# A change to a kernel

A Trainium2 kernel in Tile. Each change is traced through the code before it is run; then its result is given, and at the end why.

## The inputs

From the reference program:

~~~python
D_MODEL = 1024
BATCH = 1
SEQ = 256
DEPTH = 2
N_MIXERS = 2
N_A_LAYERS = (DEPTH + N_MIXERS - 1) // N_MIXERS
N_B_LAYERS = DEPTH // N_MIXERS
D_FF = 4 * D_MODEL
RMS_EPS = 1e-6
ROPE_THETA = 10000.0
N_MOD = 6
D_RNN = 1280
LRU_BLOCKS = 5
LRU_BLOCK = D_RNN // LRU_BLOCKS
CONV_WIDTH = 4
LRU_C = 8.0
N_HEADS = 16
HEAD_DIM = D_MODEL // N_HEADS
KV_DIM = HEAD_DIM
IDX_HEADS = 8
IDX_DIM = 64
TOPK_MAX = 256
Q_BLOCK = 128
B_WIDTHS = (N_HEADS * HEAD_DIM, KV_DIM, KV_DIM, IDX_HEADS * IDX_DIM, IDX_DIM, IDX_HEADS)
B_IN = sum(B_WIDTHS)
B_SPLITS = tuple(int(v) for v in np.cumsum(B_WIDTHS)[:-1])
GRID_W = 64
NA_HEADS = 8
NA_HEAD_DIM = 64
NA_WIN_ROWS = 8
NA_WIN_COLS = 16
NA_WIDTH = NA_HEADS * NA_HEAD_DIM
MLA_HEADS = 8
MLA_Q_RANK = 384
MLA_KV_RANK = 256
MLA_NOPE_DIM = 64
MLA_ROPE_DIM = 32
MLA_V_DIM = 64
MLA_WIDTH = MLA_HEADS * MLA_V_DIM
ROPE_BASE = 10000.0
N_EXPERTS = 16
EC_CAPACITY = 2
EXPERT_FF = 1024
PLE_DIM = 256
IN_COLS = sum(IN_SPLITS)
def setup_inputs(seed=0):
    out = dict(first_inputs(seed))
    for name, value in second_inputs(seed + 1).items():
        if name != "x":
            out[name + "_2"] = value
    return out
def setup_inputs(seed=0):
    import zlib
    import numpy as np
    out = dict(_drawn_inputs(seed))
    spreads = {}
    factors = {'norm_mix_g': 2.783,
     'norm_ffn_g': 2.921,
     'a_conv_b': 3.345,
     'a_gate_r_b': 8.0,
     'a_gate_i_b': 7.833,
     'b_q_norm_g': 8.0,
     'b_k_norm_g': 8.0,
     'norm_mix_2': 7.951,
     'na_rpb_2': 8.0,
     'mla_q_norm_2': 8.0,
     'mla_kv_norm_2': 8.0,
     'norm_moe_2': 7.766,
     'norm_ple_2': 8.0,
     'norm_final_2': 5.653}
    for name, (base, spread) in spreads.items():
        noise = np.random.default_rng([zlib.crc32(name.encode()), seed]).standard_normal(out[name].shape)
        drawn = base * np.exp(spread * noise) if base else spread * noise
        out[name] = __import__('jax').numpy.asarray(drawn.astype(out[name].dtype))
    for name, factor in factors.items():
        out[name] = (out[name] * factor).astype(out[name].dtype)
    return out
~~~

## The kernel

This version passes the check below. Parts that the changes do not touch are left out, as marked.

~~~python
from contextlib import ExitStack
import numpy as np
import concourse.bass as bass
import concourse.tile as tile
from concourse import mybir
from concourse._compat import with_exitstack
F32 = mybir.dt.float32
F32R = mybir.dt.float32r
AF = mybir.ActivationFunctionType
ALU = mybir.AluOpType
AX = mybir.AxisListType
PSUM = bass.MemoryType.PSUM
D = 1024
T = 256
# ... lines 15 to 66 left out
def _layout(inp):
# ... lines 68 to 109 left out
    ci = np.clip(c2[None] - cq[:, None] + 15, 0, 30)
    rl = np.arange(2)
    e = np.arange(6)
    ri = (e[None] - 2) - rl[:, None] + 7
    z = a["na_rpb_2"][:, :, ri][..., ci]
    z = np.where(inside, z, np.float32(NEG))
# ... lines 116 to 120 left out
    o["norm_final"] = np.broadcast_to(a["norm_final_2"][None], (128, D))
    return {k: np.ascontiguousarray(v) for k, v in o.items()}
# ... lines 123 to 162 left out
def body(ctx: ExitStack, tc, A, out, dbg=None):
    nc = tc.nc
    ve, sc, gp, pe = nc.vector, nc.scalar, nc.gpsimd, nc.tensor
    ctx.enter_context(tc.manual_schedule())
    fix = ctx.enter_context(tc.tile_pool(name="fix", bufs=1))
# ... lines 168 to 172 left out
    act = [fix.tile([128, 8, T], F32R, name=f"act{i}") for i in range(2)]
    act2 = [fix.tile([128, 8, T], F32R, name=f"act2{i}") for i in range(2)]
# ... lines 175 to 177 left out
    modc = fix.tile([128, 2, 48], F32, name="modc")
    condR = fix.tile([128, NK, 32], F32, name="condR")
    sml = fix.tile([128, 512], F32, name="sml")
    selT = fix.tile([128, T], F32, name="selT")
    ones_row = fix.tile([16, T], F32, name="ones_row")
    gp.memset(ones_row, 1.0)
# ... lines 184 to 198 left out
    def mark(nm):
        MARKS.append((nm, counted["n"]))
    def tmp():
        return tmpp.tile([128, 512], F32, name="tmp")
# ... lines 203 to 205 left out
    def psA():
        return psp.tile([128, 512], F32, name="psA")
    def psW():
        return psp.tile([128, 512], F32, name="psW")
# ... lines 210 to 212 left out
    def VC(name, i=0, n=None):
        o, w = COLS[name]
        return col[:, o + i:o + (w if n is None else i + n)]
    ident = C("ident")
    plan = []
    def load(key, *parts):
        plan.append((key, parts))
    def load_cols(key, src, c0, n):
# ... lines 221 to 229 stand in the diff
    def load_ffn(l):
        for j in range(16):
# ... lines 232 to 244 stand in the diff
    load_cols(("bin", 0), A["b_w_in"], 0, 200)
    for i in range(3):
        load_k512(("bin", 1 + i), A["b_w_in"], 200 + 512 * i)
    load_ada(1, 1)
    for i in range(4):
        load_rows(("bout", i), A["b_w_out"], 2 * i, 2)
    load_ada(1, 2)
    load_ffn(1)
    for l in range(2):
        w = A["w_in_2"][l]
        for i in range(4):
            load_cols(("naqk", l, i), w, 256 * i, 256)
        load_k512(("nav", l), w, 1024)
        for i, n in enumerate((256, 256, 160)):
            load_cols(("lat", l, i), w, 1536 + 256 * i, n)
        for i, n in enumerate((512, 256)):
            load(("wq", l, i), (V3(3, n), A["mla_wq_up_2"][l][:, 512 * i:512 * i + n].rearrange("(k p) n -> p k n", p=128)))
        load_rows(("wkv", l), A["mla_wkv_up_2"][l], 0, 2)
        for i in range(8):
            load_cols(("gate", l, i), w, 2208 + 256 * i, 256)
        for nm in ("na", "mla"):
            for i in range(2):
                load((nm + "o", l, i), (V3(4, 512), A[f"w_{nm}_o_2"][l][:, 512 * i:512 * i + 512]
                                        .rearrange("(k p) n -> p k n", p=128)))
        for i in range(4):
            load_rows(("wout", l, i), A["w_out_2"][l], 2 * i, 2)
        for e in range(16):
            if e == 12:
                load_rows(("plew", l), A["ple_w_2"][l], 0, 2)
            for nm in ("1", "3", "2"):
                for i in range(4):
                    load_rows(("moe" + nm, l, e, i), A[f"moe_w{nm}_2"][l, e], 2 * i, 2)
        for i in range(4):
            load_rows(("pleg", l, i), A["ple_gate_w_2"][l], 2 * i, 2)
    sc.dma_start(out=col, in_=A["cols"])
    sc.dma_start(out=con, in_=A["consts"])
    gp.dma_start(out=xt, in_=A["x"].rearrange("(t p) d -> p t d", p=128))
# ... lines 282 to 289 left out
    def pieces_cols(key):
        for f in range(2):
            piece_cols(key, f, 256, f == 1)
    def pieces_rows(key):
        for i in range(2):
            piece_row(key, i, i == 1)
# ... lines 296 to 298 left out
                piece(key + (i,), lambda s, j=j: V3(4, 512)(s)[:, 2 * j:2 * j + 2, :], j == 1)
    def pieces_ffn(l):
        for n in range(34):
            if n < 32:
                piece_cols(("f1", l, n // 2), n % 2, 256, n % 2 == 1)
            if n >= 2:
                piece_row(("f2", l, (n - 2) // 2), n % 2, n % 2 == 1)
# ... lines 306 to 320 stand in the diff
    for i in range(4):
        piece(("bin", 0), lambda s, i=i: V3(NK, 200)(s)[:, 2 * i:2 * i + 2, :], i == 3)
    for i in range(3):
        pieces_k512(("bin", 1 + i))
    barriers.add(len(pieces))
    for i in range(4):
        pieces_rows(("bout", i))
    barriers.add(len(pieces))
    pieces_ffn(1)
    for l in range(2):
        for i in range(4):
            pieces_cols(("naqk", l, i))
        pieces_k512(("nav", l))
        for i in range(2):
            pieces_cols(("lat", l, i))
        piece_cols(("lat", l, 2), 0, 160, False)
        piece_cols(("lat", l, 2), 1, 160, True, 32)
        for i, nf in enumerate((2, 1)):
# ... lines 339 to 342 left out
        for i in range(8):
            pieces_cols(("gate", l, i))
        for nm in ("nao", "mlao"):
            for i in range(2):
                for f in range(2):
                    piece((nm, l, i), lambda s, f=f: V3(4, 512)(s)[:, :, f * 256:f * 256 + 256], f == 1)
        for i in range(4):
            pieces_rows(("wout", l, i))
        barriers.add(len(pieces))
        for i in range(4):
            pieces_rows(("pleg", l, i))
        barriers.add(len(pieces))
    ready = {}
    pos = {"split": 0, "use": 0}
    def split_next():
# ... lines 358 to 365 left out
        sc.activation(out=h, in_=src, func=AF.Copy)
        ve.tensor_tensor(out=lw, in0=src, in1=h.bitcast(F32), op=ALU.subtract)
# ... lines 368 to 371 left out
    def use_piece(key):
        i = pos["use"]
        assert pieces[i][0] == key, (pieces[i][0], key)
        while pos["split"] <= i:
            split_next()
        while pos["split"] < len(pieces) and pos["split"] <= i + LOOK and pieces[pos["split"]][0] in st.where:
            if any(i < b <= pos["split"] for b in barriers):
                break
            split_next()
        pos["use"] += 1
        return ready.pop(i)
    def look_ahead():
        i = pos["use"]
        while pos["split"] < len(pieces) and pos["split"] < i + LOOK + 1 and pieces[pos["split"]][0] in st.where:
            split_next()
    def mm3(ps, s_hi, s_lo, m_hi, m_lo, first, last):
        pe.matmul(ps, s_hi, m_hi, start=first, stop=False)
        pe.matmul(ps, s_lo, m_hi, start=False, stop=False)
        pe.matmul(ps, s_hi, m_lo, start=False, stop=last)
    def ws(ps, key, rhs, c0=0, pc=None):
        wh, wl = pc if pc is not None else use_piece(key)
        k = wh.shape[1]
        for i in range(k):
            sl = slice(c0, c0 + 128)
            mm3(ps, wh[:, i, sl], wl[:, i, sl], rhs[0][:, i, :], rhs[1][:, i, :], i == 0, i == k - 1)
    def wm(banks, key, lhs, k0, ktot, kl=None):
        wh, wl = use_piece(key)
        kk, ncol = wh.shape[1], wh.shape[2]
        kl = k0 if kl is None else kl
        for i in range(kk):
            k = k0 + i
            for tt in range(NT):
                xh = lhs[0][:, kl + i, tt * 128:tt * 128 + 128]
                xl = lhs[1][:, kl + i, tt * 128:tt * 128 + 128]
                for n, b in enumerate(banks[tt]):
                    w = min(512, ncol - 512 * n)
                    mm3(b[:, 0:w], xh, xl, wh[:, i, 512 * n:512 * n + w], wl[:, i, 512 * n:512 * n + w],
                        k == 0, k == ktot - 1)
    def rstd_of(ss, n, width):
        v = small(width)
        ve.tensor_scalar(out=v, in0=ss, scalar1=1.0 / n, scalar2=EPS, op0=ALU.mult, op1=ALU.add)
        r = small(width)
        gp.tensor_tensor(out=r, in0=v, in1=mhalf[:, 0:width], op=ALU.pow)
        return r
    def newton_rsqrt(y, v, t):
        ve.tensor_scalar(out=y.bitcast(mybir.dt.int32), in0=v.bitcast(mybir.dt.int32), scalar1=-0.5,
                         scalar2=1597463007.0, op0=ALU.mult, op1=ALU.add)
# ... lines 419 to 424 left out
    def norm_x():
        ss = small(4)
        for tt in range(NT):
            if tt == 0:
                sc.activation(out=xn[:, tt], in_=xt[:, tt], func=AF.Square, accum_out=ss[:, tt:tt + 1])
# ... lines 430 to 437 left out
    def split_to(hi, lo, ps, a=None, b=None):
        n = ps.shape[-1]
        t = tmp()[:, 0:n]
        if a is None:
            sc.activation(out=hi, in_=ps, func=AF.Copy)
            ve.tensor_tensor(out=lo, in0=ps, in1=hi.bitcast(F32), op=ALU.subtract)
            return
        if b is None:
            sc.activation(out=hi, in_=ps, func=AF.Copy, scale=a)
            ve.scalar_tensor_tensor(out=lo, in0=ps, scalar=a, in1=hi.bitcast(F32), op0=ALU.mult, op1=ALU.subtract)
            return
        sc.activation(out=hi, in_=ps, func=AF.Identity, scale=a, bias=b)
        ve.tensor_scalar(out=t, in0=ps, scalar1=a, scalar2=b, op0=ALU.mult, op1=ALU.add)
        gp.tensor_tensor(out=lo, in0=t, in1=hi.bitcast(F32), op=ALU.subtract)
    def transpose_x(dst, a, b):
        for c2 in range(4):
            ps = psW()
# ... lines 455 to 458 left out
            for c in (2 * c2, 2 * c2 + 1):
                o = (c % 2) * 256
                split_to(dst[0][:, c, :], dst[1][:, c, :], ps[:, o:o + 256], a[:, c:c + 1],
                         None if b is None else b[:, c:c + 1])
    def transpose_to(dst, c0, src, nch):
        for c2 in range(nch // 2):
            ps = psW()
# ... lines 466 to 469 left out
            k = c0 + 2 * c2
            split_to(dst[0][:, k:k + 2, :].rearrange("p k t -> p (k t)"),
                     dst[1][:, k:k + 2, :].rearrange("p k t -> p (k t)"), ps)
    def dump(i):
        if dbg is not None:
            gp.dma_start(out=dbg[i].rearrange("(t p) d -> p t d", p=128), in_=xt)
    cond = VC("cond")
    sig = small(8)
    sc.activation(out=sig, in_=cond, func=AF.Sigmoid)
    ve.tensor_tensor(out=cond, in0=cond, in1=sig, op=ALU.mult)
    ve.tensor_copy(condR, cond.unsqueeze(2).broadcast_to([128, NK, 32]))
    mhalf = sml[:, 0:4]
    gp.memset(mhalf, -0.5)
    gp.memset(sml[:, 4:5], 1.0)
    def ada_mm(l, g):
        ps = psW()
        for k in range(NK):
            w = st.get(("ada", l, g, k))
            for q in range(4):
                pe.matmul(ps[32 * q:32 * q + 32, :], condR[:, k, :], w[:, 512 * q:512 * q + 512],
                          start=k == 0, stop=k == NK - 1, tile_position=(0, 32 * q))
            st.done(("ada", l, g, k))
        t = tmp()
        sc.activation(out=t, in_=ps, func=AF.Copy)
# ... lines 494 to 503 stand in the diff
        a = sml[:, 416 + 8 * (v // 2):424 + 8 * (v // 2)]
        ve.scalar_tensor_tensor(out=a, in0=modv(l, v), scalar=1.0, in1=g, op0=ALU.add, op1=ALU.mult)
        return a
    grow = [misc[:, 3072 + 1024 * i:4096 + 1024 * i] for i in range(2)]
    def g_rows(l, v, dst):
        for n in range(2):
            ps = psW()
            for c in range(4):
                k = 8 * v + 4 * n + c
                pe.matmul(ps[:, c * 128:c * 128 + 128], modc[:, l, k:k + 1].broadcast_to([128, 128]), ident,
                          start=True, stop=True)
            sc.activation(out=dst[:, 512 * n:512 * n + 512], in_=ps, func=AF.Copy)
    def add_out(banks, g):
        for tt in range(NT):
            for n in range(2):
                sl = slice(512 * n, 512 * n + 512)
                if g is None:
                    ve.tensor_tensor(out=xt[:, tt, sl], in0=banks[tt][n], in1=xt[:, tt, sl], op=ALU.add)
                elif isinstance(g, float):
                    ve.scalar_tensor_tensor(out=xt[:, tt, sl], in0=banks[tt][n], scalar=g, in1=xt[:, tt, sl],
                                            op0=ALU.mult, op1=ALU.add)
                else:
                    t = tmp()
                    ve.tensor_tensor(out=t, in0=banks[tt][n], in1=g[:, sl], op=ALU.mult)
                    ve.tensor_tensor(out=xt[:, tt, sl], in0=t, in1=xt[:, tt, sl], op=ALU.add)
    def ffn(l, hold=0):
        banks = [[psA(), psA()], [psA(), psA()]]
        hid = {}
        for n in range(34):
            if n < 32:
                ps = psW()
                ws(ps[:, 0:256], ("f1", l, n // 2), act)
                t = tmp()
# ... lines 537 to 539 left out
                gp.tensor_tensor(out=s, in0=r, in1=r, op=ALU.mult)
                sc.activation(out=act2[0][:, slot, :], in_=r, func=AF.Square)
                ve.tensor_tensor(out=act2[1][:, slot, :], in0=s, in1=act2[0][:, slot, :].bitcast(F32), op=ALU.subtract)
            if n >= 2:
                m = n - 2
                pc = use_piece(("f2", l, m // 2))
                for tt in range(NT):
                    xh = act2[0][:, m % 8, tt * 128:tt * 128 + 128]
                    xl = act2[1][:, m % 8, tt * 128:tt * 128 + 128]
                    for nn in range(2):
                        sl = slice(512 * nn, 512 * nn + 512)
                        mm3(banks[tt][nn], xh, xl, pc[0][:, 0, sl], pc[1][:, 0, sl], m == 0, m == 31)
            if n == 25 and hold:
                st.hold(hold)
        return banks
    def second(l):
# ... lines 556 to 559 left out
        gp.dma_start(out=misc[:, 2048:5120], in_=A["na_z"][l])
        look_ahead()
        transpose_x(act, VC("norm_mix_2", 8 * l, 8), None)
        naq_t = s0[:, 0:1024].rearrange("p (c t) -> p c t", t=T)
        nak_t = s0[:, 1024:2048].rearrange("p (c t) -> p c t", t=T)
# ... lines 565 to 569 left out
        q_t = s4[:, 0:2048].rearrange("p (h t) -> p h t", t=T)
        k_t = s5[:, 0:2048].rearrange("p (h t) -> p h t", t=T)
        ga = s0[:, 0:2048].rearrange("p (c t) -> p c t", t=T)
        gb = s2[:, 0:2048].rearrange("p (c t) -> p c t", t=T)
        ones = sml[:, 4:5]
        rsq = sml[:, 96:100]
        krope = sml[:, 128:192].rearrange("p (t n) -> p t n", t=NT)
        mx = sml[:, 192:208].rearrange("p (h t) -> p h t", t=NT)
        rsum = sml[:, 208:224].rearrange("p (t h) -> p t h", t=NT)
        mark('naqk')
        for j in range(4):
            ps = psW()
            ws(ps[:, 0:256], ("naqk", l, j // 2), act)
            sc.activation(out=naq_t[:, j, :], in_=ps[:, 0:256], func=AF.Copy, scale=0.125)
        for j in range(4):
            ps = psW()
            ws(ps[:, 0:256], ("naqk", l, 2 + j // 2), act)
            sc.activation(out=nak_t[:, j, :], in_=ps[:, 0:256], func=AF.Copy)
        def na_s(h):
            o = 64 * (h % 2)
            ps = psW()
# ... lines 591 to 593 left out
            t = tmp()
            for tt in range(NT):
                sl = slice(256 * tt, 256 * tt + 256)
                e = 128 if tt == 0 else 0
                ve.tensor_tensor_reduce(out=t[:, sl], in0=ps[:, sl], in1=na_z[:, h, e:e + 256], scale=1.0,
                                        scalar=-3.0e38, op0=ALU.add, op1=ALU.max, accum_out=mx[:, h, tt:tt + 1])
            ve.tensor_scalar(out=mx[:, h, :], in0=mx[:, h, :], scalar1=-1.0, scalar2=None, op0=ALU.mult)
            for tt in range(NT):
                sl = slice(256 * tt, 256 * tt + 256)
                sc.activation(out=t[:, sl], in_=t[:, sl], func=AF.Exp, bias=mx[:, h, tt:tt + 1],
                              accum_out=rsum[:, tt, h:h + 1])
            prob[h] = t
        def ml_s(h):
            ps = psW()
# ... lines 608 to 610 left out
            t = tmp()
            ve.tensor_reduce(out=mx[:, h, :], in_=ps.rearrange("p (t s) -> p t s", t=NT), axis=AX.X, op=ALU.max)
            ve.tensor_scalar(out=mx[:, h, :], in0=mx[:, h, :], scalar1=-(96.0 ** -0.5), scalar2=None, op0=ALU.mult)
            for tt in range(NT):
                sl = slice(256 * tt, 256 * tt + 256)
# ... lines 616 to 618 left out
        def att_t(h):
# ... lines 620 to 625 left out
            pt = tmp()
# ... lines 627 to 631 left out
        def att_pv(h, val):
            pt = prob.pop((h, "t"))
# ... lines 634 to 672 left out
        def f_krope():
            ps = psW()
            pc = use_piece(("lat", l, 2))
# ... lines 676 to 712 left out
        def f_wkv(f):
            ps = [psW(), psW()]
            up(ps, use_piece(("wkv", l)), 3, 512, 2)
            for tt in range(NT):
                v = ps[tt].rearrange("p (h e) -> p h e", e=128)
                sc.activation(out=k_n[:, tt, 4 * f:4 * f + 4, 0:64], in_=v[:, :, 0:64], func=AF.Copy,
                              scale=rsq[:, 2 + tt:3 + tt])
# ... lines 720 to 732 left out
        def f_gate(i):
            dst = ga if i < 8 else gb
# ... lines 735 to 781 left out
        for nm, src, g in (("nao", oa, ga), ("mlao", ob, gb)):
            for f in range(4):
                pc = use_piece((nm, l, f // 2))
# ... lines 785 to 796 left out
        banks = [[psA(), psA()], [psA(), psA()]]
# ... lines 798 to 804 left out
        gp.dma_start(out=wr, in_=A["w_router"][l])
# ... lines 806 to 820 left out
        sc.activation(out=xnh, in_=xn, func=AF.Copy)
        ps = psW()
# ... lines 823 to 831 left out
        ve.tensor_reduce(out=nm_, in_=psv, axis=AX.X, op=ALU.max)
        ve.tensor_tensor(out=lg, in0=psv, in1=nm_.unsqueeze(2).broadcast_to([128, NT, 16]), op=ALU.subtract)
        sc.activation(out=lg, in_=lg, func=AF.Exp)
        ve.tensor_reduce(out=rs, in_=lg, axis=AX.X, op=ALU.add)
        ve.reciprocal(rs, rs)
        ve.tensor_tensor(out=aff, in0=lg, in1=rs.unsqueeze(2).broadcast_to([128, NT, 16]), op=ALU.mult)
        ps = psW()
# ... lines 839 to 847 left out
        ve.tensor_tensor(out=xnl, in0=xn, in1=xnh.bitcast(F32), op=ALU.subtract)
        ve.tensor_scalar(out=mk, in0=af_t, scalar1=-0.5, scalar2=None, op0=ALU.is_lt)
        w1_ = tmp()
        cum, sl_ = w1_[0:16, 0:256], w1_[0:16, 256:512]
        ve.tensor_tensor_scan(out=cum, data0=ones_row[0:16, :], data1=mk, initial=0.0, op0=ALU.mult, op1=ALU.add)
        ve.tensor_tensor(out=sl_, in0=cum, in1=mk, op=ALU.mult)
        ve.tensor_scalar(out=sl_, in0=sl_, scalar1=-1.0, scalar2=None, op0=ALU.add)
        ps = psW()
# ... lines 856 to 879 left out
        def scatter_mat(g):
            es = slice(4 * g, 4 * g + 4)
            t = tmp()
# ... lines 883 to 886 left out
            ps = psW()
# ... lines 888 to 890 left out
        mark('gather')
        gather(0)
        for e in range(16):
            mark(f'e{e}')
            g, el = e // 4, e % 4
            x_ = xg[g % 2]
            ph = psW()
            for j, nm in enumerate(("1", "3")):
                for i in range(4):
                    key = ("moe" + nm, l, e, i)
# ... lines 901 to 907 left out
                if j == 0:
                    hs = tmp()
# ... lines 910 to 915 left out
            ps = psW()
            for j in range(2):
                pe.transpose(ps[:, 128 * j:128 * j + 128], hs[:, 256 + 128 * j:384 + 128 * j], ident)
            ht = tmp()
            sc.activation(out=ht[:, 0:256], in_=ps[:, 0:256], func=AF.Copy)
            po = psW()
# ... lines 922 to 931 left out
            for q in range(4):
                if q % 2:
                    ve.tensor_copy(o4[32 * el:32 * el + 32, 256 * q:256 * q + 256], po[32 * q:32 * q + 32, 0:256])
                else:
                    sc.activation(out=o4[32 * el:32 * el + 32, 256 * q:256 * q + 256], in_=po[32 * q:32 * q + 32, 0:256],
                                  func=AF.Copy)
# ... lines 938 to 941 left out
            if el == 3:
                banks = [[psA(), psA()], [psA(), psA()]]
                for tt in range(NT):
                    for n in range(2):
                        pe.matmul(banks[tt][n], selT[:, 128 * tt:128 * tt + 128], o4[:, 512 * n:512 * n + 512],
                                  start=True, stop=True)
                add_out(banks, None)
            if e == 13:
                hold = st.take(2)
                pw = hold[0][:, 0:2048].rearrange("p (t d) -> p t d", t=NT)
                pT = hold[1][:, 0:512].rearrange("p (k t) -> p k t", t=T)
                gp.dma_start(out=pT, in_=A["pT"][l].rearrange("(k p) t -> p k t", p=128))
                w = V3(2, 1024)(st.get(("plew", l)))
                banks = [[psA(), psA()], [psA(), psA()]]
                for tt in range(NT):
                    for n in range(2):
                        for k in range(2):
                            pe.matmul(banks[tt][n], pT[:, k, 128 * tt:128 * tt + 128], w[:, k, 512 * n:512 * n + 512],
                                      start=k == 0, stop=k == 1)
                        sc.activation(out=pw[:, tt, 512 * n:512 * n + 512], in_=banks[tt][n], func=AF.Copy)
                st.done(("plew", l))
        dump(5 + 3 * l)
        mark('ple')
        r = norm_x()
        scale_x(r)
        look_ahead()
        transpose_x(act, VC("norm_ple_2", 8 * l, 8), None)
        banks = [[psA(), psA()], [psA(), psA()]]
        for k in range(8):
            wm(banks, ("pleg", l, k // 2), act, k, 8)
        for tt in range(NT):
            for n in range(2):
                sl = slice(512 * n, 512 * n + 512)
                t = tmp()
                sc.activation(out=t, in_=banks[tt][n], func=AF.Tanh, scale=0.5)
# ... lines 977 to 979 left out
            st.held += hold
        else:
            st.give(hold)
        dump(6 + 3 * l)
    r = norm_x()
    scale_x(r)
# ... lines 986 to 991 stand in the diff
    sc.activation(out=tb_, in_=tb_, func=AF.Exp)
    ve.tensor_scalar(out=tc_, in0=tb_, scalar1=2.0, scalar2=None, op0=ALU.add)
    ve.reciprocal(tc_, tc_)
    ve.tensor_tensor(out=tb_, in0=tb_, in1=tc_, op=ALU.mult)
    ve.tensor_tensor(out=tc_, in0=tb_, in1=tb_, op=ALU.mult)
    ve.tensor_scalar(out=c8, in0=tc_, scalar1=1.0 / 15, scalar2=1.0 / 13, op0=ALU.mult, op1=ALU.add)
    for d in (11, 9, 7, 5, 3, 1):
        ve.tensor_tensor(out=c8, in0=c8, in1=tc_, op=ALU.mult)
        ve.tensor_scalar(out=c8, in0=c8, scalar1=1.0 / d, scalar2=None, op0=ALU.add)
    ve.tensor_tensor(out=c8, in0=c8, in1=tb_, op=ALU.mult)
    ve.tensor_scalar(out=c8, in0=c8, scalar1=2.0, scalar2=None, op0=ALU.mult)
# ... lines 1003 to 1009 stand in the diff
    hA = gain_cols(0, 1, VC("norm_mix_g", 0, 8))
    transpose_x(act, hA, modv(0, 0))
    held = st.take(4)
    class Chunks:
        def __init__(self, at, where):
            self.at, self.where = at, where
        def __call__(self, c, n=1):
            i = self.at + c
            s = self.where[i // 8]
            return s[:, (i % 8) * T:(i % 8 + n) * T].rearrange("p (c t) -> p c t", t=T)
    bx = Chunks(0, [misc[:, 0:2048], misc[:, 2048:3072]])
    bg, br_, bi_ = Chunks(0, held), Chunks(10, held), Chunks(20, held)
# ... lines 1022 to 1047 stand in the diff
        sc.activation(out=xb[:, :, 4:4 + T], in_=px.rearrange("p (c t) -> p c t", t=T), func=AF.Copy)
        for f in range(2):
            c = 2 * n + f
            o = bx(c)[:, 0, :]
            ve.tensor_scalar(out=o, in0=xb[:, f, 1:1 + T], scalar1=VC("conv_w", c, 1), scalar2=VC("conv_b", c, 1),
                             op0=ALU.mult, op1=ALU.add)
# ... lines 1054 to 1105 stand in the diff
    transpose_x(act, fA, modv(0, 3))
    mark('ffn0')
    banks = ffn(0)
    add_out(banks, grow[1])
    dump(1)
    r = norm_x()
    scale_x(r)
    mark('ada10')
    st.hold(5)
    ada_mm(1, 0)
    held = st.take(5)
    look_ahead()
    hA = gain_cols(1, 1, VC("norm_mix_g", 8, 8))
# ... lines 1119 to 1121 left out
    q_t = s3[:, 0:2048].rearrange("p (c t) -> p c t", t=T)
    qi_n = s1[:, 0:1024].rearrange("p (t h e) -> p t h e", t=NT, e=64)
    qi_t = s1[:, 1024:2048].rearrange("p (c t) -> p c t", t=T)
# ... lines 1125 to 1147 left out
    gp.dma_start(out=gq, in_=A["qk_g"])
    dc = C("dsa_c").rearrange("p (t n) -> p t n", t=NT)
    dsn = C("dsa_s").rearrange("p (t n) -> p t n", t=NT)
    for tt in range(NT):
        for (cc, ss, o) in ((cq, sq, 0), (ck, sk, 64)):
            gp.tensor_tensor(out=cc[:, tt], in0=dc[:, tt], in1=gq[:, o:o + 64], op=ALU.mult)
            gp.tensor_tensor(out=ss[:, tt, 0:32], in0=dsn[:, tt, 0:32], in1=gq[:, o + 32:o + 64], op=ALU.mult)
            gp.tensor_tensor(out=ss[:, tt, 32:64], in0=dsn[:, tt, 32:64], in1=gq[:, o:o + 32], op=ALU.mult)
    def rope(dst, src, c, s, H):
        n = H * 64
        t1 = tmp()[:, 0:n].rearrange("p (h e) -> p h e", e=64)
        t2 = tmp()[:, 0:n].rearrange("p (h e) -> p h e", e=64)
        def bc(x):
            return x.unsqueeze(1).broadcast_to([128, H, x.shape[-1]])
        ve.tensor_tensor(out=t1, in0=src, in1=bc(c), op=ALU.mult)
        ve.tensor_tensor(out=t2[:, :, 0:32], in0=src[:, :, 32:64], in1=bc(s[:, 0:32]), op=ALU.mult)
        ve.tensor_tensor(out=t2[:, :, 32:64], in0=src[:, :, 0:32], in1=bc(s[:, 32:64]), op=ALU.mult)
        ve.tensor_tensor(out=dst, in0=t1, in1=t2, op=ALU.add)
    mark('dsa_in')
    banks = [[psA()], [psA()]]
    for i in range(4):
        wm(banks, ("bin", 0), act, 2 * i, 8)
    for tt in range(NT):
        sc.activation(out=kk_n[:, tt, 0:200], in_=banks[tt][0][:, 0:200], func=AF.Copy)
    banks = [[psA()], [psA()]]
    for i in range(4):
        wm(banks, ("bin", 1, i // 2), act, 2 * i, 8)
    for tt in range(NT):
        sc.activation(out=qi_n[:, tt].rearrange("p h e -> p (h e)"), in_=banks[tt][0], func=AF.Copy)
    ksq = tmp()
    for tt in range(NT):
        ve.tensor_scalar(out=wv[:, tt], in0=kk_n[:, tt, 64:72], scalar1=8.0 ** -0.5, scalar2=None, op0=ALU.mult)
# ... lines 1180 to 1182 left out
        ve.scalar_tensor_tensor(out=ksq[:, tt * 64:tt * 64 + 64], in0=kk_n[:, tt, 72:136], scalar=1.0,
                                in1=kk_n[:, tt, 72:136], op0=ALU.mult, op1=ALU.mult, accum_out=kvr[:, tt:tt + 1])
    ve.tensor_scalar(out=kv2, in0=kvr, scalar1=1.0 / 64, scalar2=EPS, op0=ALU.mult, op1=ALU.add)
    gp.tensor_tensor(out=kv3, in0=kv2, in1=mhalf[:, 0:2], op=ALU.pow)
    ps = psW()
    for tt in range(NT):
        pe.transpose(ps[:, tt * 128:tt * 128 + 128], dup[:, tt].rearrange("p u n -> p (u n)"), ident)
    sc.activation(out=ki_t, in_=ps[:, 0:256], func=AF.Copy)
    for c2 in range(2):
        ps = psW()
# ... lines 1193 to 1196 left out
        sc.activation(out=qi_t[:, 2 * c2:2 * c2 + 2, :].rearrange("p c t -> p (c t)"), in_=ps, func=AF.Copy)
    def span(tt):
        return 128 * (tt + 1)
    def index_head(tt, h):
        ps = psW()
# ... lines 1202 to 1205 left out
        t = tmp()[:, 0:n]
        sc.activation(out=t, in_=ps[:, 0:n], func=AF.Relu, scale=0.125)
# ... lines 1208 to 1215 left out
        ve.tensor_tensor(out=work[:, tt, 0:n], in0=score[:, tt, 0:n], in1=causal[:, tt, 0:n], op=ALU.add)
# ... lines 1217 to 1219 left out
        ve.tensor_scalar(out=work[:, tt, 0:n], in0=work[:, tt, 0:n], scalar1=-2.0e38, scalar2=NEG,
                         op0=ALU.is_gt, op1=ALU.mult)
        ve.tensor_tensor(out=work[:, tt, 0:n], in0=work[:, tt, 0:n], in1=causal[:, tt, 0:n], op=ALU.add)
    bq = [[[psA()], [psA()]], None]
    step = 0
    for i in range(4):
        wm(bq[0], ("bin", 2, i // 2), act, 2 * i, 8)
# ... lines 1227 to 1229 left out
    for tt in range(NT):
        sc.activation(out=q_n[:, tt, 0:8].rearrange("p h e -> p (h e)"), in_=bq[0][tt][0], func=AF.Copy)
    bq[1] = [[psA()], [psA()]]
    for i in range(4):
        wm(bq[1], ("bin", 3, i // 2), act, 2 * i, 8)
    for tt in range(NT):
        sc.activation(out=q_n[:, tt, 8:16].rearrange("p h e -> p (h e)"), in_=bq[1][tt][0], func=AF.Copy)
    for tt in range(NT):
        rope(dup2[:, tt, 0:1, :], kk_n[:, tt, 72:136].unsqueeze(1), ck[:, tt], sk[:, tt], 1)
        ve.tensor_scalar(out=dup2[:, tt, 0, :], in0=dup2[:, tt, 0, :], scalar1=kv3[:, tt:tt + 1], scalar2=None, op0=ALU.mult)
        ve.tensor_copy(dup2[:, tt, 1, :], dup2[:, tt, 0, :])
    ps = psW()
    for tt in range(NT):
        pe.transpose(ps[:, tt * 128:tt * 128 + 128], dup2[:, tt].rearrange("p u n -> p (u n)"), ident)
    sc.activation(out=k_t, in_=ps[:, 0:256], func=AF.Copy)
    for tt in range(NT):
        select(tt)
    for tt in range(NT):
        for hh in range(2):
            t = tmp()
            src = q_n[:, tt, 8 * hh:8 * hh + 8]
            gp.tensor_tensor(out=t.rearrange("p (h e) -> p h e", e=64), in0=src, in1=src, op=ALU.mult)
# ... lines 1252 to 1254 left out
    ve.tensor_scalar(out=vq, in0=rqf, scalar1=1.0 / 64, scalar2=EPS, op0=ALU.mult, op1=ALU.add)
    newton_rsqrt(rqf, vq, nt_)
    ve.tensor_scalar(out=rqf, in0=rqf, scalar1=0.125, scalar2=None, op0=ALU.mult)
# ... lines 1258 to 1261 left out
    for c2 in range(4):
        ps = psW()
        for c in range(2):
            for tt in range(NT):
                h = 4 * c2 + 2 * c
                pe.transpose(ps[:, c * 256 + tt * 128:c * 256 + tt * 128 + 128],
                             q_n[:, tt, h:h + 2, :].rearrange("p h e -> p (h e)"), ident)
# ... lines 1269 to 1275 stand in the diff
    def dsa_s(tt, h):
        n = span(tt)
        o = 64 * (h % 2)
        ps = psW()
        pe.matmul(ps[:, 0:n], q_t[o:o + 64, h // 2, tt * 128:tt * 128 + 128], k_t[o:o + 64, 0:n], start=True, stop=True)
        t = tmp()
        ve.tensor_tensor_reduce(out=t[:, 0:n], in0=ps[:, 0:n], in1=work[:, tt, 0:n], scale=1.0, scalar=-3.0e38,
                                op0=ALU.add, op1=ALU.max, accum_out=tmx[:, tt, h:h + 1])
        ve.scalar_tensor_tensor(out=tmx[:, tt, h:h + 1], in0=tmx[:, tt, h:h + 1], scalar=-1.0, in1=rq[:, tt, h:h + 1],
                                op0=ALU.mult, op1=ALU.mult)
        sc.activation(out=t[:, 0:n], in_=t[:, 0:n], func=AF.Exp, scale=rq[:, tt, h:h + 1], bias=tmx[:, tt, h:h + 1],
                      accum_out=rsum[:, tt, h:h + 1])
        prob[tt, h] = t
    def dsa_pv(tt, h):
        n = span(tt)
        t = prob.pop((tt, h))
        ps = psW()
        for kc in range(tt + 1):
            pe.transpose(ps[:, kc * 128:kc * 128 + 128], t[:, kc * 128:kc * 128 + 128], ident)
        pt = tmp()
        ve.tensor_copy(pt[:, 0:n], ps[:, 0:n])
        if h % 8 == 0:
            o_ps[tt] = psA()
        o = 64 * (h % 8)
        for kc in range(tt + 1):
            pe.matmul(o_ps[tt][:, o:o + 64], pt[:, kc * 128:kc * 128 + 128], kk_n[:, kc, 136:200],
                      start=kc == 0, stop=kc == tt)
        if h % 8 == 7:
            hs = slice(h - 7, h + 1)
            ri = small(8)
            ve.reciprocal(ri, rsum[:, tt, hs])
# ... lines 1307 to 1309 left out
    mark('dsa_att')
    todo = [(tt, h) for h in range(16) for tt in range(NT)]
    for i in range(len(todo) + 2):
        if i < len(todo):
            dsa_s(*todo[i])
        if i >= 2:
            dsa_pv(*todo[i - 2])
    mark('dsa_out')
    transpose_to(act, 0, o_n, 8)
# ... lines 1319 to 1324 stand in the diff
        wm(banks, ("bout", k // 2), act, k, 8)
    add_out(banks, grow[0])
    dump(2)
    r = norm_x()
    scale_x(r)
    look_ahead()
    transpose_x(act, fA, modv(1, 3))
    mark('ffn1')
    banks = ffn(1, 6)
    add_out(banks, grow[1])
# ... lines 1335 to 1338 left out
    gp.dma_start(out=nf, in_=A["norm_final"])
    r = norm_x()
    for tt in range(NT):
        for n in range(2):
            sl = slice(512 * n, 512 * n + 512)
# ... lines 1344 to 1346 left out
_INS = ["x", "cols", "consts", "ada_w", "a_w_in", "a_gates", "a_w_out", "b_w_in", "qk_g", "b_w_out", "ffn_w1", "ffn_w2",
        "pT", "w_in_2", "na_z", "mla_wq_up_2", "mla_wkv_up_2", "w_na_o_2", "w_mla_o_2", "w_out_2", "w_router",
        "moe_w1_2", "moe_w3_2", "moe_w2_2", "ple_gate_w_2", "ple_w_2", "norm_final"]
def kernel(**inputs):
# ... lines 1351 to 1360 left out
    out = nc.dram_tensor("out_0_dram", (T, D), F32, kind="ExternalOutput").ap()
# ... lines 1362 to 1364 left out
    return np.asarray(r.results[0]["out_0_dram"]).reshape(1, T, D)
~~~

## The check

Each version is built for the chip and then run in the instruction-level simulator with its race detector on. The run must end, and the outputs must be finite and agree with the reference within bounds. A version can fail by a data race, a semaphore race, a deadlock, NaN or inf, wrong values, a read of memory that it has not written, or a refusal by the build. The simulator fills memory that was never written with NaN and refuses most reads of bytes that still belong to an earlier tile. Tile gives a tile its slot at its first write; tiles of one tag take their slots in the order in which the code first writes them, while other ready work may be reordered; a deadlock over slots is found when the kernel is built. The race detector takes semaphore waits and drains, with what follows from them, as order. Queue order serves between TensorE's matmuls and transposes, except in the row-tile case below; on another engine it does not order a compute instruction's write after an earlier compute instruction's read, whatever the distance. It also counts as data races, when nothing orders them, two engines on one PSUM bank and 32-partition quadrant, reads included; two matmuls from different row tiles of one tiling mode into one bank and quadrant; and two Pool instructions in which different Q7 cores both read or both write the same 16 partitions, the cores being counted from each operand's start partition. A wait on an engine's compute instruction covers its earlier compute instructions. Most reads of SBUF or PSUM bytes last written under another tensor's name are refused, padding included.

## Change 1, to the kernel above

~~~diff
--- before.py
+++ after.py
@@ -221,9 +221,13 @@
         load(key, (V3(NK, n), src[:, c0:c0 + n].rearrange("(k p) n -> p k n", p=128)))
     def load_rows(key, src, k0, k):
         load(key, (V3(k, src.shape[1]), rows(src, k0, k)))
+    ADA = ((0, 1), (3, 4), (2, 5))
     def load_ada(l, g):
         for k in range(NK):
-            load(("ada", l, g, k), (lambda s: s, A["ada_w"][l][128 * k:128 * k + 128, 2048 * g:2048 * g + 2048]))
+            w = A["ada_w"][l][128 * k:128 * k + 128, :]
+            a, b = ADA[g]
+            load(("ada", l, g, k), (lambda s: s.rearrange("p (v n) -> p v n", v=2),
+                                    w.rearrange("p (v n) -> p v n", n=1024)[:, a:b + 1:b - a, :]))
     def load_k512(key, src, c0):
         for i in range(2):
             load(key + (i,), (V3(4, 512), src[512 * i:512 * i + 512, c0:c0 + 512].rearrange("(k p) n -> p k n", p=128)))
@@ -232,13 +236,16 @@
             load_cols(("f1", l, j), A["ffn_w1"][l], 256 * j, 256)
             load_rows(("f2", l, j), A["ffn_w2"][l], 2 * j, 2)
     load_ada(0, 0)
-    for n in range(5):
-        load_cols(("ain", n, 0), A["a_w_in"][n], 0, 256)
-        load_cols(("ain", n, 1), A["a_w_in"][n], 256, 256)
-        load_rows(("ag", n), A["a_gates"][n], 0, 4)
-    load_ada(0, 1)
-    for i in range(5):
-        load_rows(("aout", i), A["a_w_out"], 2 * i, 2)
+    for n in range(8):
+        if n < 5:
+            load_cols(("ain", n, 0), A["a_w_in"][n], 0, 256)
+            load_cols(("ain", n, 1), A["a_w_in"][n], 256, 256)
+        if 1 <= n < 6:
+            load_rows(("ag", n - 1), A["a_gates"][n - 1], 0, 4)
+        if n == 6:
+            load_ada(0, 1)
+        if n >= 3:
+            load_rows(("aout", n - 3), A["a_w_out"], 2 * (n - 3), 2)
     load_ada(0, 2)
     load_ffn(0)
     load_ada(1, 0)
@@ -306,15 +313,15 @@
     def pieces_gates(n):
         for g in range(2):
             piece(("ag", n), lambda s, g=g: s[:, 512 * g:512 * g + 512].rearrange("p (k c) -> p k c", c=256), g == 1)
-    for n in range(5):
-        pieces_cols(("ain", n, 0))
-        pieces_cols(("ain", n, 1))
-        if n:
+    barriers = set()
+    for n in range(8):
+        if n < 5:
+            pieces_cols(("ain", n, 0))
+            pieces_cols(("ain", n, 1))
+        if 1 <= n < 6:
             pieces_gates(n - 1)
-    pieces_gates(4)
-    barriers = set()
-    for i in range(5):
-        pieces_rows(("aout", i))
+        if n >= 3:
+            pieces_rows(("aout", n - 3))
     barriers.add(len(pieces))
     pieces_ffn(0)
     barriers.add(len(pieces))
@@ -494,10 +501,11 @@
         pt = psW()
         for j in range(4):
             pe.transpose(pt[:, j * 128:j * 128 + 128], t[:, j * 128:j * 128 + 128], ident)
+        a, b = ADA[g]
         ve.tensor_tensor(
-            out=modc[:, l, 16 * g:16 * g + 16].rearrange("p (q j) -> p q j", j=4),
-            in0=pt.rearrange("p (j q i) -> p q j i", q=4, i=32)[:, :, :, 0],
-            in1=VC("ada_b", 48 * l + 16 * g, 16).rearrange("p (q j) -> p q j", j=4), op=ALU.add)
+            out=modc[:, l, :].rearrange("p (v q j) -> p v q j", q=2, j=4)[:, a:b + 1:b - a],
+            in0=pt.rearrange("p (j v q i) -> p v q j i", v=2, q=2, i=32)[:, :, :, :, 0],
+            in1=VC("ada_b", 48 * l, 48).rearrange("p (v q j) -> p v q j", q=2, j=4)[:, a:b + 1:b - a], op=ALU.add)
     def modv(l, v):
         return modc[:, l, 8 * v:8 * v + 8]
     def gain_cols(l, v, g):
@@ -986,6 +994,7 @@
     lam = VC("lam")
     c8 = sml[:, 16:26]
     nc8 = sml[:, 32:42]
+    c4 = sml[:, 448:458]
     ta_, tb_, tc_ = sml[:, 48:58], sml[:, 64:74], sml[:, 80:90]
     ve.tensor_scalar(out=ta_, in0=lam, scalar1=-1.0, scalar2=None, op0=ALU.mult)
     ve.tensor_tensor(out=tb_, in0=ta_, in1=lam, op=ALU.min)
@@ -1003,7 +1012,7 @@
     ve.tensor_scalar(out=ta_, in0=ta_, scalar1=0.0, scalar2=None, op0=ALU.max)
     ve.tensor_tensor(out=c8, in0=c8, in1=ta_, op=ALU.add)
     ve.tensor_scalar(out=nc8, in0=c8, scalar1=-8.0, scalar2=None, op0=ALU.mult)
-    ve.tensor_scalar(out=c8, in0=c8, scalar1=8.0, scalar2=None, op0=ALU.mult)
+    ve.tensor_scalar(out=c4, in0=c8, scalar1=4.0, scalar2=None, op0=ALU.mult)
     mark('ada00')
     st.hold(4)
     ada_mm(0, 0)
@@ -1022,26 +1031,14 @@
     xbp = [misc[:, 4096 + 520 * i:4616 + 520 * i].rearrange("p (c t) -> p c t", t=T + 4) for i in range(2)]
     for t in xbp:
         gp.memset(t[:, :, 0:4], 0.0)
-    mark('lru_in')
-    def lru_gates(n):
-        h = (n % 4) * 2
-        rhs = [a[:, h:h + 2, :] for a in act2]
-        for g, nm in enumerate(("br", "bi")):
-            pc = use_piece(("ag", n))
-            ps = psW()
-            for f in range(2):
-                ws(ps[:, f * 256:f * 256 + 256], None, rhs, c0=f * 128, pc=pc)
-            dst = br_ if g == 0 else bi_
-            for f in range(2):
-                sc.activation(out=dst(2 * n + f)[:, 0, :], in_=ps[:, f * 256:f * 256 + 256], func=AF.Sigmoid,
-                              bias=VC(nm, 2 * n + f, 1))
-        ve.tensor_tensor(out=bx(2 * n, 2), in0=bx(2 * n, 2), in1=bi_(2 * n, 2),
-                         op=ALU.mult)
-        for f in range(2):
-            c = 2 * n + f
-            sc.activation(out=bi_(c)[:, 0, :], in_=br_(c)[:, 0, :], func=AF.Tanh, scale=c8[:, c:c + 1])
-    for n in range(5):
-        px, pg = psA(), psA()
+    mark('lru')
+    banks = [[psA(), psA()], [psA(), psA()]]
+    hT2 = [[a[:, 2 * i:2 * i + 2, :] for a in act2] for i in range(4)]
+    pss = {}
+    def flat(x):
+        return x.rearrange("p c t -> p (c t)")
+    def lru_in(n):
+        px = psW()
         for f in range(2):
             ws(px[:, f * 256:f * 256 + 256], ("ain", n, 0), act)
         xb = xbp[n % 2]
@@ -1054,52 +1051,84 @@
             for j in range(1, 4):
                 ve.scalar_tensor_tensor(out=o, in0=xb[:, f, 1 + j:1 + j + T], scalar=VC("conv_w", 10 * j + c, 1),
                                         in1=o, op0=ALU.mult, op1=ALU.add)
-        h = (n % 4) * 2
-        sc.activation(out=act2[0][:, h:h + 2, :], in_=bx(2 * n, 2), func=AF.Copy)
-        ve.tensor_tensor(out=act2[1][:, h:h + 2, :], in0=bx(2 * n, 2),
-                         in1=act2[0][:, h:h + 2, :].bitcast(F32), op=ALU.subtract)
+        pss["g"] = psW()
         for f in range(2):
-            ws(pg[:, f * 256:f * 256 + 256], ("ain", n, 1), act)
-        sc.activation(out=bg(2 * n, 2), in_=pg.rearrange("p (c t) -> p c t", t=T), func=AF.Copy)
-        if n:
-            lru_gates(n - 1)
-    lru_gates(4)
-    mark('ada01')
-    ada_mm(0, 1)
+            ws(pss["g"][:, f * 256:f * 256 + 256], ("ain", n, 1), act)
+        h = hT2[n % 2]
+        sc.activation(out=h[0], in_=bx(2 * n, 2), func=AF.Copy)
+        gp.tensor_tensor(out=h[1], in0=bx(2 * n, 2), in1=h[0].bitcast(F32), op=ALU.subtract)
+    def lru_gate(n):
+        t = tmp()
+        z = tmp()
+        gbf = flat(bg(2 * n, 2))
+        sc.activation(out=gbf, in_=pss["g"], func=AF.Copy)
+        sc.activation(out=t, in_=gbf, func=AF.Square)
+        ve.tensor_scalar(out=t, in0=t, scalar1=0.044715, scalar2=1.0, op0=ALU.mult, op1=ALU.add)
+        gp.tensor_tensor(out=z, in0=t, in1=gbf, op=ALU.mult)
+        sc.activation(out=z, in_=z, func=AF.Tanh, scale=float(np.sqrt(2.0 / np.pi)))
+        ve.scalar_tensor_tensor(out=gbf, in0=z, scalar=1.0, in1=gbf, op0=ALU.add, op1=ALU.mult)
+    def lru_ri(n):
+        for g, nm in enumerate(("br", "bi")):
+            pc = use_piece(("ag", n))
+            ps = psW()
+            for f in range(2):
+                ws(ps[:, f * 256:f * 256 + 256], None, hT2[n % 2], c0=f * 128, pc=pc)
+            dst = br_ if g == 0 else bi_
+            for f in range(2):
+                sc.activation(out=dst(2 * n + f)[:, 0, :], in_=ps[:, f * 256:f * 256 + 256], func=AF.Sigmoid,
+                              bias=VC(nm, 2 * n + f, 1))
+        gp.tensor_tensor(out=bx(2 * n, 2), in0=bx(2 * n, 2), in1=bi_(2 * n, 2), op=ALU.mult)
+    def lru_a(n):
+        for f in range(2):
+            c = 2 * n + f
+            sc.activation(out=bi_(c)[:, 0, :], in_=br_(c)[:, 0, :], func=AF.Exp, scale=nc8[:, c:c + 1])
+        for f in range(2):
+            c = 2 * n + f
+            sc.activation(out=br_(c)[:, 0, :], in_=br_(c)[:, 0, :], func=AF.Tanh, scale=c4[:, c:c + 1])
+    def lru_b(n):
+        r_, a_, u_, g_ = [flat(z(2 * n, 2)) for z in (br_, bi_, bx, bg)]
+        sc.activation(out=r_, in_=r_, func=AF.Sqrt)
+        ve.scalar_tensor_tensor(out=r_, in0=a_, scalar=1.0, in1=r_, op0=ALU.add, op1=ALU.mult)
+        ve.tensor_tensor(out=u_, in0=u_, in1=r_, op=ALU.mult)
+        for f in range(2):
+            c = 2 * n + f
+            ve.tensor_tensor_scan(out=br_(c)[:, 0, :], data0=bi_(c)[:, 0, :], data1=bx(c)[:, 0, :], initial=0.0,
+                                  op0=ALU.mult, op1=ALU.add)
+        gp.tensor_tensor(out=g_, in0=g_, in1=r_, op=ALU.mult)
+    def lru_y(n):
+        y = hT2[2 + n % 2]
+        sc.activation(out=y[0], in_=bg(2 * n, 2), func=AF.Copy, scale=0.5)
+        ve.scalar_tensor_tensor(out=flat(y[1]), in0=flat(bg(2 * n, 2)), scalar=0.5, in1=flat(y[0]).bitcast(F32),
+                                op0=ALU.mult, op1=ALU.subtract)
+    def lru_out(n):
+        for k in (2 * n, 2 * n + 1):
+            wm(banks, ("aout", n), hT2[2 + n % 2], k, 10, kl=k % 2)
+    for n in range(8):
+        if n < 5:
+            lru_in(n)
+        if 2 <= n < 7:
+            lru_b(n - 2)
+        if 1 <= n < 6:
+            lru_ri(n - 1)
+        if n < 5:
+            lru_gate(n)
+        if 1 <= n < 6:
+            lru_a(n - 1)
+        if 2 <= n < 7:
+            lru_y(n - 2)
+        if n == 6:
+            mark('ada01')
+            ada_mm(0, 1)
+        if n >= 3:
+            lru_out(n - 3)
+    mark('ada02')
+    ada_mm(0, 2)
     g_rows(0, 2, grow[0])
-    look_ahead()
-    for n in range(5):
-        for c in (2 * n, 2 * n + 1):
-            sc.activation(out=br_(c)[:, 0, :], in_=br_(c)[:, 0, :], func=AF.Exp, scale=nc8[:, c:c + 1])
-        t = tmp().rearrange("p (c t) -> p c t", t=T)
-        ve.tensor_scalar(out=t, in0=bi_(2 * n, 2), scalar1=1.0, scalar2=None, op0=ALU.add)
-        ve.reciprocal(t, t)
-        ve.tensor_tensor(out=t, in0=t, in1=bi_(2 * n, 2), op=ALU.mult)
-        ve.tensor_scalar(out=bi_(2 * n, 2), in0=t, scalar1=2.0, scalar2=1.0e-34, op0=ALU.mult, op1=ALU.max)
-    for n in range(5):
-        sc.activation(out=bg(2 * n, 2), in_=bg(2 * n, 2), func=AF.Gelu_apprx_tanh)
-    mark('lru_out')
-    banks = [[psA(), psA()], [psA(), psA()]]
-    for n in range(5):
-        sc.activation(out=bi_(2 * n, 2), in_=bi_(2 * n, 2), func=AF.Sqrt)
-        ve.tensor_tensor(out=bx(2 * n, 2), in0=bx(2 * n, 2), in1=bi_(2 * n, 2), op=ALU.mult)
-        for c in (2 * n, 2 * n + 1):
-            ve.tensor_tensor_scan(out=bi_(c)[:, 0, :], data0=br_(c)[:, 0, :], data1=bx(c)[:, 0, :], initial=0.0,
-                                  op0=ALU.mult, op1=ALU.add)
-        ve.tensor_tensor(out=bg(2 * n, 2), in0=bg(2 * n, 2), in1=bi_(2 * n, 2), op=ALU.mult)
-        ya = act if n < 4 else act2
-        cy = slice(2 * (n % 4), 2 * (n % 4) + 2)
-        sc.activation(out=ya[0][:, cy, :], in_=bg(2 * n, 2), func=AF.Copy)
-        ve.tensor_tensor(out=ya[1][:, cy, :], in0=bg(2 * n, 2), in1=ya[0][:, cy, :].bitcast(F32), op=ALU.subtract)
-        for k in (2 * n, 2 * n + 1):
-            wm(banks, ("aout", k // 2), ya, k, 10, kl=k % 8)
     st.give(held)
     add_out(banks, grow[0])
     dump(0)
     r = norm_x()
     scale_x(r)
-    mark('ada02')
-    ada_mm(0, 2)
     fA = gain_cols(0, 4, VC("norm_ffn_g", 0, 8))
     g_rows(0, 5, grow[1])
     look_ahead()
@@ -1269,7 +1298,6 @@
         sc.activation(out=q_t[:, 2 * c2:2 * c2 + 2, :].rearrange("p c t -> p (c t)"), in_=ps, func=AF.Copy)
     mark('ada11')
     ada_mm(1, 1)
-    g_rows(1, 2, grow[0])
     look_ahead()
     prob = {}
     o_ps = {}
@@ -1319,6 +1347,7 @@
     st.give(held)
     ada_mm(1, 2)
     fA = gain_cols(1, 4, VC("norm_ffn_g", 8, 8))
+    g_rows(1, 2, grow[0])
     g_rows(1, 5, grow[1])
     banks = [[psA(), psA()], [psA(), psA()]]
     for k in range(8):
~~~

### Trace

1. The hunks in diff order.
- `ADA`, `load_ada`: each ada load becomes two 1024-column blocks of one 2048-column slot.
- Load plan: ain, ag and aout interleaved, `load_ada(0, 1)` at n=6.
- Piece list: the same interleave; `barriers` is created earlier.
- `ada_mm` tail: 4-D views of `modc`, `pt` and `ada_b`.
- `c4` at `sml[:, 448:458]`; `c8` stays unscaled.
- LRU: one eight-trip pipeline, `px`/`pss["g"]` from psW, four psA `banks`, four quarters of `act2`, in-place use of `bg`, `br_`, `bi_`, `bx`.
- `ada_mm(0, 2)` moves before `add_out`; `g_rows(1, 2, grow[0])` moves after `ada_mm(1, 2)`.

2. Does the strided slice choose the right modulation vectors? `a:b + 1:b - a` gives 0:2:1 = {0,1}, 3:5:1 = {3,4}, 2:6:3 = {2,5}. Source shape is [128,2,1024], and destination `s.rearrange("p (v n) -> p v n", v=2)` is the same. `ada_mm` reads the flat slot by `w[:, 512 * q:512 * q + 512]`, so PSUM row group q' holds v = q'//2 and half q'%2. After the transposes, column j*128 + 32*q' + i of `pt` splits as `(j v q i)`, and column 8v + 4q + j of `modc` receives it. `VC("ada_b", 48 * l, 48)` has the same split. All three operands have shape [128,2,2,4]: three free dims, and the Trainium skill's page on DVE scalar operands gives the two-tensor layout as three 3-D patterns. Only `pt` is in PSUM. This closes.

3. Is any vector read before its group is computed? `gain_cols(0, 1)` and `modv(0, 0)` follow group 0. `gain_cols(0, 4)` and `modv(0, 3)` need group 1, run at n=6. `g_rows(0, 2)` and `g_rows(0, 5)` follow `ada_mm(0, 2)`. In layer 1, `gain_cols(1, 4)` needs group 1 (`ada_mm(1, 1)`), and both `g_rows` calls now follow `ada_mm(1, 2)`. Leaving the early `g_rows(1, 2, ...)` in place would have read unwritten columns; the diff removes it.

4. Do plan, pieces and uses agree? Uses at n=0: ain0,0 twice, ain0,1 twice. n=1: ain1, then ag0 twice. n=4: ain4, ag3, aout1 twice. n=5: ag4, aout2. n=6: ada01, aout3. n=7: aout4. The piece list yields this sequence, so the assertion in `use_piece` holds. The plan has the same order with ada01 before aout3 and ada02 after aout4. Lookahead splits only keys in `st.where`, that is, already issued loads, so it cannot demand aout3 ahead of ada01's slots. The barrier after aout stops splitting into ffn. Four slots stay held over `ada_mm(0, 2)` now, as the old code did over `ada_mm(0, 1)`.

5. Can PSUM slots deadlock? `banks` first writes its four psA tiles at n=3, and nothing else takes psA in the loop. `ffn` already holds four psA at once, so four exist. `pss["g"]` is written in `lru_in(n)` and read by ACT in `lru_gate(n)`, after two psW tiles of `lru_ri(n-1)`. The sequence is px, pg, ri0, ri1, next px. With three psW slots, ri1 takes px's slot, freed by the earlier `sc.activation(out=xb...)`; with four it takes a fresh one. The psW count is on a left-out line; eight banks minus four psA leave up to four. No printed line shows a cycle.

6. Are the `act2` quarters reused safely? `lru_in(n)` writes quarter n%2, and `lru_ri(n-1)` at the same trip reads the other. At n=2, quarter 0 is rewritten after `lru_ri(0)` of n=1. `lru_y(n-2)` writes quarter 2+n%2, while `lru_out(n-3)` reads the one written a trip earlier. For n=3: y(1) writes quarter 3, out(0) reads quarter 2. At n=7, out(4) reads quarter 2 written at n=6. These are slices of the one `act2` tile pair, so write-after-read is tracked and given waits. `kl=k % 2` stays within the two chunks; start falls at k=0, stop at k=9.

7. Is the recurrence order sound? Chunk 2: in and gate at n=2; ri and a at n=3; b and y at n=4; out at n=5. In `lru_ri`, Pool multiplies `bx` by the i gate before `lru_a` overwrites `bi_` with a; the split copy in `h` was taken before. `lru_a` reads `br_` for Exp first and then replaces it by Tanh. `lru_b` takes Sqrt, multiplies by (a+1), scales `bx`, scans into `br_`, then gates `bg`. Each in-place operand has identical input and output ranges. Two chunks starting at even index never cross a 2048-column slot, so `flat` is contiguous.

8. Is the mathematics equal? With x = 8·c·r, a = exp(-x). (1-a)/(1+a) = tanh(x/2), and x/2 = `c4`·r. (1+a)·sqrt of that equals sqrt(1-a²), matching the old 2·tanh/(1+tanh) form. `c4` and `nc8` both read the unscaled softplus; no printed line still needs 8c. c ≥ 0 and a sigmoid give a nonnegative Sqrt input, so the removed 1e-34 floor guards no NaN. GELU: t = 0.044715·g²+1, z = t·g, tanh(√(2/π)·z), then (1+z)·g; the 0.5 comes in both halves of `lru_y`. The two parts sum to 0.5·bg.

9. Overlaps in fixed buffers: `bx` uses misc 0:2560, `grow[0]` 3072:4096, `xbp` 4096:5136. `g_rows(0, 2)` writes only `grow[0]`, and `grow[1]` is written after the loop. `c4` at 448 clears `gain_cols` (416:424, 432:440). Any use of 448:458 on left-out lines does not show.

10. Engines: new Pool operands are all SBUF and span 128 partitions, so core ownership agrees. The PSUM read of `pss["g"]` is on ACT. F32R low parts from Pool and from DVE have the same form as in `split_to`. In `lru_gate`, `t` and `z` are first written in code order.

11. Weighing: the riskiest new access is `pss["g"]` held across two psW allocations; ACT's earlier read of `px` frees the slot needed, given three or more psW slots. The regrouped ada columns come next and close by the index arithmetic. No fault follows from the printed lines, so the forecast is a pass, with the unseen psW depth and store code as remaining doubt.

Verdict before the run: it passes the check (chance of passing: 80 in 100).

### Result

The version passed the check.

## Why change 1 passed

A near version read memory that it had not written, or went out of bounds:

~~~text
RuntimeError: Attempt to read data for sbuf tensor modc_80 (id: 14) accessed memory that's uninitialized
~~~

From that version to this one:

~~~diff
--- before.py
+++ after.py
@@ -1299,5 +1299,4 @@
     mark('ada11')
     ada_mm(1, 1)
-    g_rows(1, 2, grow[0])
     look_ahead()
     prob = {}
@@ -1349,4 +1348,5 @@
     ada_mm(1, 2)
     fA = gain_cols(1, 4, VC("norm_ffn_g", 8, 8))
+    g_rows(1, 2, grow[0])
     g_rows(1, 5, grow[1])
     banks = [[psA(), psA()], [psA(), psA()]]
~~~

The regrouping could most easily break a read of modulation vector 2. Under `ADA = ((0, 1), (3, 4), (2, 5))`, `ada_mm(1, 1)` writes only vectors 3 and 4 of layer 1, that is `modc` columns 24 to 39. Vector 2, columns 16 to 23, is written by `ada_mm(1, 2)`; under the old `16 * g` columns group 1 held vectors 2 and 3. `g_rows(1, 2, grow[0])` feeds `modc[:, l, k:k + 1]` with k = 16 to 23 to a matmul. In this version that line stands after `ada_mm(1, 2)` and before `add_out(banks, grow[0])`, so every column it reads is written.

The near version differs only in keeping that call straight after `ada_mm(1, 1)`. Its run stopped with a read of `modc_80` that "accessed memory that's uninitialized". The message names the tensor and not the instruction; the early `g_rows` is the reader, since its place is the only difference and columns 16 to 23 of layer 1 are not yet written there. The rule comes from the check: a version can fail by a read of memory that it has not written. In layer 0, `g_rows(0, 2, grow[0])` likewise follows `ada_mm(0, 2)`.

On a chip. No chip run of this version is shown, and a pass in the simulator leaves that open.

The trace in hindsight. Step 3 decided it: it matched `gain_cols`, `modv` and `g_rows` reads to their new groups, though it did not list `gain_cols(1, 1)`, `modv(1, 0)` or `modv(1, 3)`, and said that the early `g_rows(1, 2, ...)` "would have read unwritten columns", which is the fault of the near version. Step 11 ranked `pss["g"]` as the riskiest access and the ada columns next; the run of the near version shows the regrouping failing where a reader keeps its old place; the column arithmetic of step 2 is the same in both versions. Step 5 rested on the psW depth and step 9 on possible uses of columns 448:458, both on left-out lines. The pass settles for the checker that neither breaks this version, though it does not state the depth.

To carry over. When a change regroups which call computes which vectors, list for every reader the call that now writes its columns, in each layer, and check that this call stands earlier in the code.
